# A change to a kernel

A Trainium2 kernel in raw Bass. Each change is traced through the code before it is run; then its result is given, and at the end why.

## The inputs

From the reference program:

~~~python
D_MODEL = 2048
BATCH = 1
SEQ = 256
DEPTH = 2
HEAD_DIM = 64
BLOCK = 128
WINDOW = 128
A_HEADS = D_MODEL // HEAD_DIM
A_KV_HEADS = 4
A_GROUP = A_HEADS // A_KV_HEADS
A_Q_DIM = A_HEADS * HEAD_DIM
A_KV_DIM = A_KV_HEADS * HEAD_DIM
B_HEADS = D_MODEL // HEAD_DIM
B_DIM = B_HEADS * HEAD_DIM
REL_BUCKETS = 32
REL_MAX_DIST = 128
D_FF = 5632
CONV_WIDTH = 3
LN_EPS = 1e-5
ALPHA = (2 * DEPTH) ** 0.25
BETA = (8 * DEPTH) ** -0.25
SCALE = HEAD_DIM ** -0.5
N_A_LAYERS = (DEPTH + 1) // 2
N_B_LAYERS = DEPTH // 2
kernel_name = 'hybrid_swa_sink_fox_convffn_deepnorm'
_drawn_inputs = setup_inputs
def setup_inputs(seed: int = 0) -> dict:
    key = jax.random.key(seed)
    ks = jax.random.split(key, 20)
    nrm = jax.random.normal
    f32 = jnp.float32
    x = nrm(ks[0], (BATCH, SEQ, D_MODEL), f32)
    din = D_MODEL ** -0.5
    a_w_qkv = jnp.concatenate([
        nrm(ks[1], (N_A_LAYERS, D_MODEL, A_Q_DIM), f32) * din,
        nrm(ks[2], (N_A_LAYERS, D_MODEL, A_KV_DIM), f32) * din,
        nrm(ks[3], (N_A_LAYERS, D_MODEL, A_KV_DIM), f32) * (din * BETA)], axis=-1)
    a_w_o = nrm(ks[4], (N_A_LAYERS, A_Q_DIM, D_MODEL), f32) * (A_Q_DIM ** -0.5 * BETA)
    a_sinks = nrm(ks[5], (N_A_LAYERS, A_HEADS), f32) * 0.5
    rel_bias = nrm(ks[6], (REL_BUCKETS, A_HEADS), f32) * 0.5
    b_w_qkvf = jnp.concatenate([
        nrm(ks[7], (N_B_LAYERS, D_MODEL, B_DIM), f32) * din,
        nrm(ks[8], (N_B_LAYERS, D_MODEL, B_DIM), f32) * din,
        nrm(ks[9], (N_B_LAYERS, D_MODEL, B_DIM), f32) * (din * BETA),
        nrm(ks[10], (N_B_LAYERS, D_MODEL, B_HEADS), f32) * (din * 0.5)], axis=-1)
    b_f_bias = 3.0 + 0.5 * nrm(ks[11], (N_B_LAYERS, B_HEADS), f32)
    b_w_o = nrm(ks[12], (N_B_LAYERS, B_DIM, D_MODEL), f32) * (B_DIM ** -0.5 * BETA)
    ffn_w_up = nrm(ks[13], (DEPTH, D_MODEL, 2 * D_FF), f32) * (din * BETA)
    ffn_conv_w = nrm(ks[14], (DEPTH, CONV_WIDTH, 2 * D_FF), f32) * (CONV_WIDTH ** -0.5)
    ffn_conv_b = nrm(ks[15], (DEPTH, 2 * D_FF), f32) * 0.02
    ffn_w_down = nrm(ks[16], (DEPTH, D_FF, D_MODEL), f32) * (D_FF ** -0.5 * BETA)
    ln_g = 1.0 + 0.02 * nrm(ks[17], (DEPTH, 2, D_MODEL), f32)
    ln_b = 0.02 * nrm(ks[18], (DEPTH, 2, D_MODEL), f32)
    return {'x': x, 'a_w_qkv': a_w_qkv, 'a_w_o': a_w_o, 'a_sinks': a_sinks, 'rel_bias': rel_bias,
            'b_w_qkvf': b_w_qkvf, 'b_f_bias': b_f_bias, 'b_w_o': b_w_o,
            'ffn_w_up': ffn_w_up, 'ffn_conv_w': ffn_conv_w, 'ffn_conv_b': ffn_conv_b,
            'ffn_w_down': ffn_w_down, 'ln_g': ln_g, 'ln_b': ln_b}
def setup_inputs(seed=0):
    import zlib
    import numpy as np
    out = dict(_drawn_inputs(seed))
    spreads = {}
    factors = {'a_sinks': 30.76, 'rel_bias': 3.714, 'b_f_bias': 34.2, 'ffn_conv_b': 8.0}
    for name, (base, spread) in spreads.items():
        noise = np.random.default_rng([zlib.crc32(name.encode()), seed]).standard_normal(out[name].shape)
        drawn = base * np.exp(spread * noise) if base else spread * noise
        out[name] = __import__('jax').numpy.asarray(drawn.astype(out[name].dtype))
    for name, factor in factors.items():
        out[name] = (out[name] * factor).astype(out[name].dtype)
    return out
~~~

## The kernel

This version passes the check below. Parts that the changes do not touch are left out, as marked.

~~~python
import math
from contextlib import ExitStack
import concourse.bass as bass
from concourse import mybir
FP32 = mybir.dt.float32
F32R = mybir.dt.float32r
ALU = mybir.AluOpType
ACT = mybir.ActivationFunctionType
P = 128
D = 2048
SEQ = 256
MT = SEQ // P
PLACES = (48, 48, 48, 48)
PLACED = D // P * SEQ + 64
DEPTH = 2
HD = 64
HEADS = D // HD
KV_HEADS = 4
BUCKETS = 32
MAX_DIST = 128
D_FF = 5632
COLS = 512
KT = D // P
FT = D_FF // P
HG = 8
GROUPS = HEADS // HG
UP_PAIRS = D_FF // COLS
OUT_GROUPS = D // COLS
RING = 4
AHEAD = 3
LOW_AHEAD = 2
HALVED = 3
X_PIECES = [slice(0, 2 * P), slice(2 * P, COLS)] + [slice(i * COLS, (i + 1) * COLS) for i in range(1, D // COLS)]
ALPHA = (2 * DEPTH) ** 0.25
SCALE = HD ** -0.5
LN_EPS = 1e-5
DVE_FULL = (0, 1, 2, 4, 6)
FULLS = len(DVE_FULL)
MASKED = -3.0e38
SPAN = 3 * P
SCORES_AT = (1, 7)
TURNED_AT = (5, 11)
VALUES_AT = (7, 13)
KC = KT // 2
FC = FT // 2
CH_A_KV = 0
CH_A_Q = CH_A_KV + KC
CH_O = [CH_A_Q + GROUPS * KC]
CH_UP = [CH_O[0] + OUT_GROUPS * KC]
CH_DOWN = [CH_UP[0] + 2 * UP_PAIRS * KC]
CH_B = CH_DOWN[0] + OUT_GROUPS * FC
# ... lines 52 to 54 left out
CH_END = CH_DOWN[1] + OUT_GROUPS * FC
TURN_A_KV = 0
TURN_A_Q = (2, 0)
TURN_O = [tuple(t + GROUPS // 2 for t in TURN_A_Q)]
TURN_UP = [tuple(t + 2 for t in TURN_O[0])]
TURN_DOWN = [tuple(t + UP_PAIRS for t in TURN_UP[0])]
TURN_B = tuple(t + 2 for t in TURN_DOWN[0])
# ... lines 62 to 64 left out
LATE = KT - KT // GROUPS
OUT_DONE = 2 * KT - KT // GROUPS
WOVEN_OUT = [(i, k) for ks in (range(LATE), range(LATE, KT)) for i in range(2) for k in ks]
def bucket(dist):
    exact = BUCKETS // 2
    if dist < exact:
        return dist
    return min(BUCKETS - 1, exact + int(math.log(dist / exact) / math.log(MAX_DIST / exact) * (BUCKETS - exact)))
class Links:
    def __init__(self, eng, sem):
        self.eng, self.sem, self.base, self.n = eng, sem, 0, 0
    def link(self, ins):
        ins.then_inc(self.sem, 1)
        self.n += 1
        self.eng.wait_ge(self.sem, self.base + self.n)
    def enter(self, i, per):
        self.start, self.per = self.n + (self.base if isinstance(self.base, int) else 0), per
        self.base, self.n = i * per + self.start, 0
    def leave(self, turns):
        assert self.n == self.per, (self.n, self.per)
        self.base, self.n = self.start + turns * self.per, 0
def trunk(nc, x, a_w_qkv, a_w_o, a_sinks, rel_bias, b_w_qkvf, b_f_bias, b_w_o,
          ffn_w_up, ffn_conv_w, ffn_conv_b, ffn_w_down, ln_g, ln_b, out):
    ctx = ExitStack()
    with ctx:
        def sb(name, shape, dt=FP32, where=ctx):
            return where.enter_context(nc.sbuf_tensor(name, shape, dt))
        def sem(name):
            return ctx.enter_context(nc.semaphore(name))
# ... lines 94 to 160 left out
        ps = ctx.enter_context(nc.psum_tensor("ps", [P, 8, COLS], FP32))
        S_BANK, O_BANK, PT_BANK, X_BANK = 4, 6, 7, 4
        FIRST_BANK, AGAIN_BANK = X_BANK + 3, X_BANK + 2
        rel_dram = nc.dram_tensor("rel_by_distance", (HEADS, SPAN), FP32).ap()
        cum_dram = nc.dram_tensor("minus_cumulated_decay", (HEADS, SEQ), FP32).ap()
# ... lines 166 to 196 left out
        probsT_turned = sem("probsT_turned")
        probsT_ready = sem("probsT_ready")
        pv_done = sem("pv_done")
        o_ready = sem("o_ready")
# ... lines 201 to 248 left out
        def k_tiles(w):
            return w.rearrange("(k p) n -> p k n", p=P)
        def bank(s, m):
            return ps[:, 2 * s + m, :]
        half_rows = [slice(0, HD), slice(HD, P)]
        def score_bank(j, idle):
            return (S_BANK, S_BANK + 1, 2 * idle, 2 * idle + 1)[j % 4]
        def turned_bank(j):
            return (PT_BANK, S_BANK, S_BANK + 1, O_BANK)[j % 4]
        def backwards(src):
            return src.rearrange("p (b t) -> p b t", t=P)[:, :, ::-1]
        def shift_bank(t):
            return X_BANK + (t + 1) % 4
        def wait_free(eng, s, turns):
            for m in range(MT):
                eng.wait_ge(acc_free[s][m], turns)
        @block.sync
        def _(sp):
            def load_input(i):
                sp.dma_start(res[:, :, X_PIECES[i]], x[0].rearrange("(m p) d -> p m d", p=P)[:, :, X_PIECES[i]]).then_inc(res_in[i], 16)
            def load_chunk(w, col, b4, loc, c):
                if not (isinstance(b4, int) and 4 * b4 + loc < RING):
                    sp.wait_ge(low_ready, b4 * 4 + (loc - RING + 1))
                sp.dma_start(raw[:, loc % RING], w[:, 2 * c:2 * c + 2, bass.ds(col, COLS)]).then_inc(raw_in[loc % RING], 16)
            def load_group(w, col, b4, loc0, chunks):
                for c in range(chunks):
                    load_chunk(w, col, b4, loc0 + c, c)
# ... lines 276 to 360 left out
            def first_conv_weights(l):
                for h in range(2):
                    wait_free(gp, h, TURN_UP[l][h])
                    gp.tensor_copy(cw[:, h], convcol[:, l, :, h * FT:h * FT + 4]).then_inc(cw_ready, 1)
            def conv_weights(l, n):
                for h in range(2):
                    wait_free(gp, h, n + TURN_UP[l][h])
                    gp.tensor_copy(cw[:, h], convcol[:, l, :, bass.ds(n * 4 + h * FT, 4)]).then_inc(cw_ready, 1)
            def pairs(l, count, loads):
                for i in range(OUT_GROUPS):
                    conv_weights(l, i + 1)
                    scale_piece(l, 0, count, i, i * 32 + (loads + 32))
                with gp.Fori(OUT_GROUPS + 1, UP_PAIRS) as n:
                    conv_weights(l, n)
                return loads + 32 * OUT_GROUPS
# ... lines 376 to 393 left out
                def add_query(a, m):
                    return gp.tensor_tensor(bias[:, :, a:a + P], bias[:, :, a:a + P],
                                            cumq[:, m, bass.ds(n * HG, HG)].unsqueeze(2).to_broadcast([P, HG, P]), ALU.add)
# ... lines 397 to 418 left out
            def load_table(func):
                own.link(act.activation(warm[:, :], ident[:, 0:1], func))
# ... lines 421 to 425 left out
            def split_half(c, a):
                if c == 0 and a == 0:
                    act.wait_ge(raw_half_in, 16)
                else:
                    act.wait_ge(raw_in[c], 16)
                act.activation(w_hi[:, c, a], raw[:, c, a], ACT.Copy).then_inc(high_ready if a else half_high, 1)
            def split(b4, loc):
                if isinstance(b4, int) and 4 * b4 + loc >= CH_END:
                    return
                if isinstance(b4, int) and 4 * b4 + loc < HALVED:
                    split_half(loc, 0)
                    split_half(loc, 1)
                    return
                act.wait_ge(raw_in[loc % RING], b4 * 16 + 16 * (loc // RING + 1))
                if not (isinstance(b4, int) and 4 * b4 + loc < RING):
                    act.wait_ge(chunks_used, b4 * 4 + (loc - RING + 1))
                act.activation(w_hi[:, loc % RING], raw[:, loc % RING], ACT.Copy).then_inc(high_ready, 1)
            def slots(b4, loc0, nk=KT):
                for k in range(nk):
                    if k == nk - 2:
                        split(b4, loc0 + k // 2 + AHEAD)
                    yield k
                    if k % 2 == 0 and k != nk - 2:
                        split(b4, loc0 + k // 2 + AHEAD)
            def split_run(b4, loc0, count):
                while loc0 % 4 and count:
                    split(b4, loc0)
                    loc0, count = loc0 + 1, count - 1
                if count >= 8:
                    with act.Fori(0, count // 4) as i:
                        for c in range(4):
                            split(i + (b4 + loc0 // 4), c)
                    loc0, count = loc0 + count // 4 * 4, count % 4
                for c in range(count):
                    split(b4, loc0 + c)
# ... lines 461 to 486 left out
            def q_copy(s):
                act.activation(qT[:, 0:2, :].rearrange("p a (m t) -> p (a m) t", t=P), backwards(bank(s, 0)), ACT.Copy, scale=SCALE)\
                   .then_inc(acc_free[s][0], 1)
            def turned_copy(dst, s, scale=1.0):
                act.activation(dst[:, 0:2, :], bank(s, 0).rearrange("p (a t) -> p a t", a=2), ACT.Copy, scale=scale)\
                   .then_inc(acc_free[s][0], 1)
            def exponentials(s, hc):
                act.wait_ge(scores_used, hc + s + 1)
                q, j = s // 4, s % 4
                act.activation(prob[:, s % 4, 0:P], prob[:, s % 4, 0:P], ACT.Exp, scale=-1.0, bias=nmax[:, 0, s:s + 1],
                               accum_out=rsum[:, q, 0, j:j + 1])
                act.activation(prob[:, s % 4, P:SPAN], prob[:, s % 4, P:SPAN], ACT.Exp, scale=-1.0, bias=nmax[:, 1, s:s + 1],
                               accum_out=rsum[:, q, 1, j:j + 1]).then_inc(probs_ready, 1)
            def sink_exponentials(q, hc):
                act.wait_ge(sinks_ready, 1)
                for j in range(4):
                    s = 4 * q + j
                    ins = act.activation(esink[:, q, :, j], nmax[:, :, s], ACT.Exp, bias=sinks[:, 0, hc + s:hc + s + 1])
                ins.then_inc(esinks_ready, 1)
            def spread_sums(q, quads):
                act.wait_ge(rden_ready, quads + (q + 1))
                act.wait_ge(oT_turned, quads)
                act.activation(rden_by_row[:, q, :].rearrange("p (j d) -> p j d", d=HD),
                               rden[:, q, :].unsqueeze(2).to_broadcast([P, MT * 4, HD]), ACT.Copy).then_inc(rden_spread, 1)
            def out_high(q, quads, kt, reverse):
                act.wait_ge(oT_ready, quads + (q + 1))
                src = oT[:, q].rearrange("p a t -> p (a t)")
                act.activation(oh[:, bass.ds(kt + 2 * q, 2), :].rearrange("p a (m t) -> p (a m) t", t=P),
                               backwards(src) if reverse else src.rearrange("p (a t) -> p a t", t=P), ACT.Copy).then_inc(oT_high, 1)
# ... lines 516 to 535 left out
            def layer_norm(xi):
                act.wait_ge(var_ready, xi)
                act.activation(sd[:, :], var[:, :], ACT.Sqrt).then_inc(sd_ready, 1)
            def normalise(i):
                cols = slice(i * 2 * P, (i + 1) * 2 * P)
                act.activation(res[:, 0, cols], res[:, 0, cols], ACT.Identity, scale=rstd[:, 2, 0:1],
                               bias=nmr[:, 0:1]).then_inc(z0_ready, 1)
            def norm_and_first(xi, l, s):
                layer_norm(xi)
                act.wait_ge(norm_ready, xi)
                for i in range(2):
                    normalise(i)
                xt_evacuate(xi, l, s, 0)
                for i in range(2, 6):
                    normalise(i)
                xt_evacuate(xi, l, s, 1)
                for i in range(6, KC):
                    normalise(i)
# ... lines 554 to 568 left out
                def turn(n, b4, nk=KT):
                    act.wait_ge(chunks_used, CH_A_Q + n * KC)
                    q_copy(n % 2)
                    for k in slots(b4, 0, nk):
                        attention_slot(k, (n - 1) * HG, (n - 1) * 2, (n - 1) * 4, True)
# ... lines 574 to 613 left out
            def conv(dst, h, l, n, j0, wait_sem, wait_val):
                if j0 == 0:
                    act.wait_ge(chunks_used, n * (2 * KC) + (CH_UP[l] + (h + 1) * KC))
                    act.wait_ge(cw_ready, n * 2 + (l * 2 * UP_PAIRS + h + 1))
                    act.wait_ge(wait_sem, wait_val)
                for j in (j0, j0 + 1):
                    act.activation(dst[:, j, :], ps[:, 2 * h + j // 2, (j % 2) * SEQ:(j % 2 + 1) * SEQ], ACT.Identity,
                                   scale=cw[:, h, 2, j:j + 1], bias=cw[:, h, 3, j:j + 1]).then_inc(conv_started, 1)
            def up_finish(k, l, n):
                if k in (1, 3):
                    conv(cu, 1, l, n, k - 1, hid_low, n + l * UP_PAIRS)
                if k == 9:
                    act.wait_ge(prod_ready, n + (l * UP_PAIRS + 1))
                    act.activation(hid_h[:, bass.ds(n * 4, 4), :], cu[:, :, :], ACT.Copy).then_inc(hid_high, 1)
# ... lines 628 to 685 left out
        def _(dve):
            own = Links(dve, dve_own)
            def split(b4, loc):
                if isinstance(b4, int) and 4 * b4 + loc >= CH_END:
                    return
                if isinstance(b4, int) and 4 * b4 + loc < HALVED:
                    split_half(loc, 0)
                    split_half(loc, 1)
                    return
                dve.wait_ge(high_ready, b4 * 4 + (loc + 1))
                if not (isinstance(b4, int) and 4 * b4 + loc < RING):
                    dve.wait_ge(chunks_used, b4 * 4 + (loc - RING + 1))
                s = loc % RING
                dve.tensor_tensor(w_lo[:, s], raw[:, s], w_hi[:, s].bitcast(FP32), ALU.subtract).then_inc(low_ready, 1)
            def split_half(c, a):
                if a:
                    dve.wait_ge(high_ready, c + 1)
                else:
                    dve.wait_ge(half_high, c + 1)
                dve.tensor_tensor(w_lo[:, c, a], raw[:, c, a], w_hi[:, c, a].bitcast(FP32), ALU.subtract)\
                   .then_inc(low_ready if a else half_low, 1)
            def slots(b4, loc0, nk=KT, after_norm=False):
                for k in range(nk):
                    if k == nk - 2 and not after_norm:
                        split(b4, loc0 + k // 2 + LOW_AHEAD)
                    yield k
                    if k % 2 == 0 and k != nk - 2:
                        split(b4, loc0 + k // 2 + LOW_AHEAD + (1 if after_norm else 0))
            def split_run(b4, loc0, count):
                while loc0 % 4 and count:
                    split(b4, loc0)
                    loc0, count = loc0 + 1, count - 1
                if count >= 8:
                    with dve.Fori(0, count // 4) as i:
                        for c in range(4):
                            split(i + (b4 + loc0 // 4), c)
                    loc0, count = loc0 + count // 4 * 4, count % 4
                for c in range(count):
                    split(b4, loc0 + c)
# ... lines 725 to 742 left out
            def full_tile(l, s, k, b):
                return dve.tensor_scalar(cg[:, k % 4, :], ps[:, b, (k % 2) * SEQ:(k % 2 + 1) * SEQ],
                                         lncol[:, 0, l, s, k:k + 1], lncol[:, 1, l, s, k:k + 1], ALU.mult, ALU.add)
            def first_tile(xi, l, s, k):
                if k == 0:
                    dve.wait_ge(again_turned, xi)
                    full_tile(l, s, 0, AGAIN_BANK).then_inc(first_full, 1)
                else:
                    dve.wait_ge(xt_turned, KC * xi + 1)
                    dve.wait_ge(xt_high, KC * xi + 1)
                    full_tile(l, s, 1, X_BANK).then_inc(xt_full, 1)
            def xt_full_tiles(xi, l, s, g):
                if g >= 2:
                    dve.wait_ge(xt_low, KC * xi + g - 1)
                dve.wait_ge(xt_turned, KC * xi + g + 1)
                full_tile(l, s, 2 * g, X_BANK + g % 4)
                full_tile(l, s, 2 * g + 1, X_BANK + g % 4).then_inc(xt_full, 1)
            def xt_next(xi, l, s, k):
                if k % 2 == 0 and k // 2 + 2 < KC:
                    if k == 0:
                        xt_full_tiles(xi, l, s, 2)
                    xt_evacuate(xi, l, s, k // 2 + 2)
                    if k // 2 + 3 in DVE_FULL:
                        xt_full_tiles(xi, l, s, k // 2 + 3)
            def q_copy(s):
                dve.tensor_scalar(qT[:, 2:4, :].rearrange("p a (m t) -> p (a m) t", t=P), backwards(bank(s, 1)), SCALE, None, ALU.mult)\
                   .then_inc(acc_free[s][1], 1)
            def turned_copy(dst, s, scale=None):
                src = bank(s, 1).rearrange("p (a t) -> p a t", a=2)
                if scale is None:
                    dve.tensor_copy(dst[:, 2:4, :], src).then_inc(acc_free[s][1], 1)
                else:
                    dve.tensor_scalar(dst[:, 2:4, :], src, scale, None, ALU.mult).then_inc(acc_free[s][1], 1)
# ... lines 776 to 790 left out
            def copy_probs(j, hc):
                dve.wait_ge(probsT_turned, hc + (j + 1))
                if j >= 4:
                    dve.wait_ge(pv_done, hc + 4)
                dve.tensor_copy(probT[:, j % 4, :], ps[:, turned_bank(j), 0:SPAN]).then_inc(probsT_ready, 1)
            def one_over_sums(q, hc, sink):
                dve.wait_ge(probs_ready, hc + 4 * (q + 1))
                if sink:
                    dve.wait_ge(esinks_ready, hc // 4 + q + 1)
                d = rsum[:, q].rearrange("p m j -> p (m j)")
                if sink:
                    own.link(dve.tensor_tensor(den[:, q, :], d, esink[:, q].rearrange("p m j -> p (m j)"), ALU.add))
                    d = den[:, q, :]
                dve.reciprocal(rden[:, q, :], d).then_inc(rden_ready, 1)
            def out_copy(q, hc, quads):
                dve.wait_ge(oT_low, quads)
                dve.wait_ge(pv_done, hc + 4 * (q + 1))
                dve.tensor_copy(oT[:, q], ps[:, O_BANK, :].rearrange("p (a t) -> p a t", t=SEQ)).then_inc(o_ready, 1)
            def out_norm(q, quads):
                dve.wait_ge(oT_turned, quads + (q + 1))
                dve.wait_ge(o_ready, quads + (q + 1))
                dve.tensor_tensor(oT[:, q], ps[:, S_BANK + q, :].rearrange("p (a t) -> p a t", t=SEQ), oT[:, q],
                                  ALU.mult).then_inc(oT_ready, 1)
            def out_low(q, quads, kt, reverse):
                dve.wait_ge(oT_high, quads + (q + 1))
                at = bass.ds(kt + 2 * q, 2)
                src = oT[:, q].rearrange("p a t -> p (a t)")
                dve.tensor_tensor(ol[:, at, :].rearrange("p a (m t) -> p (a m) t", t=P),
                                  backwards(src) if reverse else src.rearrange("p (a t) -> p a t", t=P),
                                  oh[:, at, :].bitcast(FP32).rearrange("p a (m t) -> p (a m) t", t=P), ALU.subtract).then_inc(oT_low, 1)
# ... lines 821 to 861 left out
            def out_residual(l, n):
                s = (n + 1) % 2
                used = CH_O[l] + (OUT_DONE // 2 if n == 0 else (n + 1) * KC)
                return residual(s, TURN_O[l][s] + n // 2, used, n, 8 * l, 3 * l + 1 if n == OUT_GROUPS - 1 else 0)
            def out_projection(l):
                for n in range(2, OUT_GROUPS):
                    out_residual(l, n - 1)
                    for k in slots(CH_O[l] // 4, n * KC):
                        pass
                return out_residual(l, OUT_GROUPS - 1)
# ... lines 872 to 884 left out
            def normalise(i):
                cols = slice(i * 2 * P, (i + 1) * 2 * P)
                dve.tensor_scalar(res[:, 1, cols], res[:, 1, cols], rstd[:, 2, 1:2], nmr[:, 1:2], ALU.mult, ALU.add)\
                   .then_inc(z1_ready, 1)
# ... lines 889 to 923 left out
                def turn(n, b4, nk=KT):
                    dve.wait_ge(chunks_used, CH_A_Q + n * KC)
                    q_copy(n % 2)
                    for k in slots(b4, 0, nk):
                        attention_slot(k, (n - 1) * HG, (n - 1) * 2, (n - 1) * 4, n - 1, True, n % 2)
                        if k == OUT_DONE:
                            out_residual(0, 0)
# ... lines 931 to 994 left out
            def conv(dst, h, l, n, j0):
                dve.wait_ge(conv_started, n * 8 + (l * 8 * UP_PAIRS + 4 * h + j0 + 2))
                for tap in (1, 0):
                    for j in (j0, j0 + 1):
                        lag = 2 - tap
                        src = ps[:, 2 * h + j // 2, (j % 2) * SEQ:(j % 2 + 1) * SEQ - lag]
                        last = dve.scalar_tensor_tensor(dst[:, j, lag:SEQ], src, cw[:, h, tap, j:j + 1], dst[:, j, lag:SEQ],
                                                        ALU.mult, ALU.add)
                        if tap == 0 and j0 == 2:
                            last.then_inc(acc_free[h][j - 2], 1)
                    if tap == 1:
                        own.link(last)
            def up_finish(k, l, n):
                if k in (3, 5):
                    conv(cu, 1, l, n, k - 3)
                if k == 7:
                    wait_free(dve, 1, n + (TURN_UP[l][1] + 1))
                    dve.wait_ge(silu_done, n + (l * UP_PAIRS + 1))
                    dve.tensor_tensor(cu[:, :, :], cu[:, :, :], cg[:, :, :], ALU.mult).then_inc(prod_ready, 1)
                if k == 11:
                    dve.wait_ge(hid_high, n + (l * UP_PAIRS + 1))
                    at = bass.ds(n * 4, 4)
                    dve.tensor_tensor(hid_l[:, at, :], cu[:, :, :], hid_h[:, at, :].bitcast(FP32), ALU.subtract).then_inc(hid_low, 1)
            def gains(n):
                dve.wait_ge(full_in, 16)
                cols = slice(n * COLS, (n + 1) * COLS)
                for m in range(MT):
                    last = dve.tensor_tensor(res[:, m, cols], res[:, m, cols], gain[:, cols], ALU.mult)
                return last
            def mlp(l):
                def turn(n, b4, first=False):
                    for k in slots(b4, 0, after_norm=first):
                        if first:
                            xt_next(1 + 2 * l, l, 0, k)
                        else:
                            up_finish(k, l, n - 1)
                    for k in slots(b4, KC):
                        if k in (3, 5):
                            conv(cg, 0, l, n, k - 3)
# ... lines 1034 to 1088 left out
        def _(pe):
            def product(s, turn, k, nk, lh, ll, slot, tile0=None, tiles=range(MT)):
                for m in tiles:
                    if k == 0:
                        pe.wait_ge(acc_free[s][m], turn)
                    rows = slice(m * P, (m + 1) * P)
                    o = bank(s, m)
                    pe.matmul(o, lh[:, k, rows], w_lo[:, slot, k % 2, :], start=(k == 0), stop=False)
                    pe.matmul(o, ll[:, k, rows], w_hi[:, slot, k % 2, :], start=False, stop=False)
                    last = pe.matmul(o, lh[:, k, rows], w_hi[:, slot, k % 2, :], start=False, stop=(k == nk - 1))
                    if k == nk - 1 and m == 0 and tile0:
                        last.then_inc(tile0, 1)
                return last
            layer = [0]
            def turned_product(s, turn, k, slot):
                xh, xl = xhs[layer[0]], xls[layer[0]]
                for j in range(4):
                    if k == 0 and j % 2 == 0:
                        pe.wait_ge(acc_free[s][j // 2], turn)
                    cols = slice(j * P, (j + 1) * P)
                    o = ps[:, 2 * s + j // 2, (j % 2) * SEQ:(j % 2 + 1) * SEQ]
                    pe.matmul(o, w_lo[:, slot, k % 2, cols], xh[:, k, :], start=(k == 0 and j % 2 == 0), stop=False,
                              skip_group_check=True)
                    pe.matmul(o, w_hi[:, slot, k % 2, cols], xl[:, k, :], start=False, stop=False, skip_group_check=True)
                    last = pe.matmul(o, w_hi[:, slot, k % 2, cols], xh[:, k, :], start=False, stop=(k == KT - 1),
                                     skip_group_check=True)
                return last
            def turned_first(s, turn, slot, xi):
                xh, xl = xhs[xi], xls[xi]
                def parts(w, xs, start=False):
                    for j in range(4):
                        if start and j % 2 == 0:
                            pe.wait_ge(acc_free[s][j // 2], turn)
                        pe.matmul(ps[:, 2 * s + j // 2, (j % 2) * SEQ:(j % 2 + 1) * SEQ], w[:, slot, 0, j * P:(j + 1) * P],
                                  xs[:, 0, :], start=start and j % 2 == 0, stop=False, skip_group_check=True)
                pe.wait_ge(first_high, xi)
                parts(w_lo, xh, True)
                parts(w_hi, xh)
                pe.wait_ge(first_low, xi)
                parts(w_hi, xl)
            def turned_group(s, turn, b4, loc0, before=None, xi=0):
                for k in range(KT):
                    loc = loc0 + k // 2
                    if k % 2 == 0:
                        if before:
                            before(k // 2)
                        pe.wait_ge(low_ready, b4 * 4 + (loc + 1))
                    if xi and k == 0:
                        turned_first(s, turn, loc % RING, xi)
                        yield k
                        continue
                    last = turned_product(s, turn, k, loc % RING)
                    if k % 2 == 1:
                        last.then_inc(chunks_used, 1)
                    yield k
            def group(s, turn, b4, loc0, lh, ll, nk=KT, before=None, tile0=None):
                for k in range(nk):
                    loc = loc0 + k // 2
                    if k % 2 == 0:
                        if before:
                            before(k // 2)
                        pe.wait_ge(low_ready, b4 * 4 + (loc + 1))
                    if tile0 is last_tile0 and k >= nk - 2:
                        if k == nk - 1:
                            for m in range(MT):
                                for kk in (k - 1, k):
                                    last = product(s, turn, kk, nk, lh, ll, loc % RING, tile0, (m,))
                    else:
                        last = product(s, turn, k, nk, lh, ll, loc % RING, tile0)
                    if k % 2 == 1:
                        last.then_inc(chunks_used, 1)
                    yield k
            def keep_clock(us, b=X_BANK + 3):
                for _ in range(round(us / 0.427)):
                    pe.matmul(ps[:, b, 0:2 * P], ident[:, :], ident[:, :].unsqueeze(1).to_broadcast([P, 2, P]),
                              start=True, stop=True)
            def narrow_product():
                xh = xhs[layer[0]]
                pe.matmul(ps[0:32, X_BANK + 3, 0:SEQ], xh[:, 0, 0:32], xh[:, 0, :], start=True, stop=True)
            def xt_turn(xi, g):
                if xi == 0:
                    pe.wait_ge(res_in[g if g < 2 else g // 2 + 1], 16)
                else:
                    pe.wait_ge(z0_ready, KC * (xi - 1) + g + 1)
                    pe.wait_ge(z1_ready, KC * (xi - 1) + g + 1)
                for a in range(2):
                    k = 2 * g + a
                    b = X_BANK + g % 4
                    if k == 0:
                        b = FIRST_BANK
                    for m in range(MT):
                        last = pe.transpose(ps[:, b, a * SEQ + m * P:a * SEQ + (m + 1) * P],
                                            res[:, m, k * P:(k + 1) * P], ident[:, :])
                    if xi and k == 0:
                        last.then_inc(first_turned, 1)
                        for m in range(MT):
                            last = pe.transpose(ps[:, AGAIN_BANK, m * P:(m + 1) * P], res[:, m, 0:P], ident[:, :])
                        last.then_inc(again_turned, 1)
                    if not xi and k == 0:
                        last.then_inc(x0_turned, 1)
                last.then_inc(xt_turned, 1)
            def halved_product(k):
                c, a = k // 2, k % 2
                for lh, w, x_sem, x_count, w_sem in ((xhs[0], w_hi, xt_high, c + 1, high_ready if a else half_high),
                                                     (xls[0], w_hi, xt_low, c + 1, None),
                                                     (xhs[0], w_lo, None, 0, low_ready if a else half_low)):
                    if x_sem and k == 0:
                        x_sem, x_count = (x0_high if x_sem is xt_high else x0_low), 1
                    if x_sem:
                        pe.wait_ge(x_sem, x_count)
                    if w_sem:
                        pe.wait_ge(w_sem, c + 1)
                    for m in range(MT):
                        last = pe.matmul(bank(0, m), lh[:, k, m * P:(m + 1) * P], w[:, c, a, :],
                                         start=(k == 0 and w_sem is half_high), stop=False)
                return last
            def first_group():
                keep_clock(1.3, 2)
                xt_turn(0, 0)
                keep_clock(0.4, 2)
                for m in range(MT):
                    pe.wait_ge(acc_free[0][m], TURN_A_KV)
                for k in range(KT):
                    c = k // 2
                    if c < HALVED:
                        last = halved_product(k)
                    else:
                        if k % 2 == 0:
                            pe.wait_ge(xt_low, c + 1)
                            pe.wait_ge(low_ready, CH_A_KV + c + 1)
                        last = product(0, TURN_A_KV, k, KT, xhs[0], xls[0], c % RING)
                    if k % 2 == 1:
                        last.then_inc(chunks_used, 1)
                    if k == 0:
                        xt_turn(0, 1)
                    if k % 2 == 1 and k // 2 + 2 < KC:
                        xt_turn(0, k // 2 + 2)
            def x_ready(xi):
                def before(c):
                    if c == 0:
                        keep_clock(3.4)
                        xt_turn(xi, 0)
                        xt_turn(xi, 1)
                        if xi:
                            return
                    pe.wait_ge(xt_low, KC * xi + c + 1)
                return before
            def x_next(xi, k):
                if k == 0:
                    if xi:
                        pe.wait_ge(xt_low, KC * xi + 1)
                    xt_turn(xi, 2)
                if k % 2 == 0 and k // 2 + 3 < KC:
                    xt_turn(xi, k // 2 + 3)
            def turn_tok(s, turn, source_free, source_turns):
                wait_free(pe, source_free, source_turns)
                wait_free(pe, s, turn)
                for j in range(4):
                    for m in range(MT):
                        last = pe.transpose(ps[:, 2 * s + j // 2, (j % 2) * SEQ + m * P:(j % 2) * SEQ + (m + 1) * P],
                                            tok[:, m, j * P:(j + 1) * P], ident[:, :])
                last.then_inc(tok_turned, 1)
            def scores(q, hc, quads, kv, first_waits, idle):
                if q == 0:
                    first_waits()
                    pe.wait_ge(oT_low, quads)
                else:
                    pe.wait_ge(scores_used, hc + 4)
                    pe.wait_ge(probsT_ready, hc + 4)
                for i in (2 * q, 2 * q + 1):
                    kt = i if kv is None else kv
                    for lo, hi, qs, ks in ((0, P, slice(0, P), slice(0, P)), (P, SPAN, slice(P, SEQ), slice(0, SEQ))):
                        for c in range(2):
                            last = pe.matmul(ps[:, score_bank(2 * i + c, idle), lo:hi], qT[half_rows[c], i, qs], kT[half_rows[c], kt, ks],
                                             start=True, stop=True)
                    last.then_inc(scores_ready, 2)
            def turn_probs(j, hc, quads):
                pe.wait_ge(probs_ready, hc + (j + 1))
                if turned_bank(j) == O_BANK:
                    pe.wait_ge(o_ready, quads + j // 4)
                for b in range(3):
                    last = pe.transpose(ps[:, turned_bank(j), b * P:(b + 1) * P], prob[:, j % 4, b * P:(b + 1) * P], ident[:, :])
                last.then_inc(probsT_turned, 1)
            def times_values(i, hc, quads, kv):
                if i % 2 == 0:
                    pe.wait_ge(o_ready, quads + i // 2)
                pe.wait_ge(probsT_ready, hc + 2 * (i + 1))
                at = i % 2 * SEQ
                for m, lo, hi in ((0, 0, SEQ), (1, SEQ, SPAN)):
                    for c in range(2):
                        j = 2 * i + c
                        cols = (j if kv is None else kv) * HD
                        last = pe.matmul(ps[half_rows[c], O_BANK, at + m * P:at + SEQ], vv[:, m, cols:cols + HD],
                                         probT[:, j % 4, lo:hi], start=(m == 0), stop=(m == 1), skip_group_check=True)
                last.then_inc(pv_done, 2)
            def turn_sums(q, quads):
                pe.wait_ge(rden_spread, quads + (q + 1))
                for a in range(2):
                    for m in range(MT):
                        last = pe.transpose(ps[:, S_BANK + q, a * SEQ + m * P:a * SEQ + (m + 1) * P],
                                            rden_by_row[:, q, (2 * m + a) * P:(2 * m + a + 1) * P], ident[:, :])
                last.then_inc(oT_turned, 1)
            def attention_slot(k, hc, quads, kv, first_waits, idle):
                for q in range(2):
                    if k == TURNED_AT[q]:
                        for j in range(4):
                            turn_probs(4 * q + j, hc, quads)
                    if k == SCORES_AT[q]:
                        scores(q, hc, quads, kv, first_waits, idle)
                if k == VALUES_AT[0]:
                    for i in (0, 1):
                        times_values(i, hc, quads, kv)
                if k == VALUES_AT[1]:
                    pe.wait_ge(scores_used, hc + HG)
                    pe.wait_ge(probsT_ready, hc + HG)
                    turn_sums(0, quads)
                    turn_sums(1, quads)
                    for i in (2, 3):
                        times_values(i, hc, quads, kv)
            def out_pair(l):
                for slot, (i, k) in enumerate(WOVEN_OUT):
                    s = (i + 1) % 2
                    if slot == 0:
                        pe.wait_ge(oT_low, 2 * GROUPS * l + 2 * (GROUPS - 2))
                    if i == 0 and k in (LATE - 4, LATE - 2):
                        pe.wait_ge(oT_low, 2 * GROUPS * l + 2 * (GROUPS - 2) + (k - (LATE - 4)) // 2 + 1)
                    if i == 0 and k in (LATE, LATE + 2):
                        pe.wait_ge(oT_low, 2 * GROUPS * l + 2 * (GROUPS - 1) + (k - LATE) // 2 + 1)
                    if i == 1 and k == 0:
                        pe.wait_ge(scores_used, (l + 1) * HEADS)
                    if slot % 2 == 0:
                        pe.wait_ge(low_ready, CH_O[l] + slot // 2 + 1)
                    last = product(s, TURN_O[l][s], k, KT, oh, ol, (slot // 2) % RING)
                    if slot % 2 == 1:
                        last.then_inc(chunks_used, 1)
                    yield slot
            def mixer_a():
                first_group()
                for k in turned_group(1, TURN_A_Q[1], CH_A_Q // 4, 0):
                    if k == 1:
                        turn_tok(0, TURN_A_KV + 1, 0, TURN_A_KV + 1)
                    if k == 5:
                        pe.wait_ge(par_in, 96)
                        rows = cg[:, :, :].rearrange("p m (a b) -> p (m a) b", b=P)
                        pe.transpose(ps[:, X_BANK, 0:P], cu[:, 0, 0:P], ident[:, :]).then_inc(par_turned, 1)
                        for l in range(DEPTH):
                            for w in range(4):
                                last = pe.transpose(ps[:, X_BANK + 1 + l, w * 2 * FT:(w + 1) * 2 * FT],
                                                    rows[0:2 * FT, 4 * l + w, :], ident[0:2 * FT, 0:2 * FT])
                            last.then_inc(par_turned, 1)
                pe.wait_ge(par_ready, 5)
                def woven(k, n):
                    def first_waits():
                        wait_free(pe, n % 2, TURN_A_Q[n % 2] + (n + 1) // 2)
                        wait_free(pe, 0, TURN_A_KV + 2)
                    attention_slot(k, (n - 1) * HG, (n - 1) * 2, n - 1, first_waits, n % 2)
                for n in range(1, GROUPS):
                    for k in turned_group((n + 1) % 2, TURN_A_Q[(n + 1) % 2] + n // 2, (CH_A_Q + n * KC) // 4, 0):
                        woven(k, n)
                for k in out_pair(0):
                    woven(k, GROUPS)
            def mixer_b():
                t0, t1 = TURN_B
                layer[0] = 2
                xh, xl = xhs[2], xls[2]
                def woven(k, n, n_idle=1):
                    def first_waits():
                        wait_free(pe, 1, n + t1)
                        wait_free(pe, 0, n * 2 + t0)
                    attention_slot(k, (n + (GROUPS - 1)) * HG, (n + (GROUPS - 1)) * 2, None, first_waits, n_idle)
                def turn(n, b4, first=False):
                    for k in turned_group(0, n * 2 + t0, b4, 0, before=x_ready(2) if first else None, xi=2 if first else 0):
                        if first:
                            x_next(2, k)
                        else:
                            woven(k, n)
                    if first:
                        pe.wait_ge(wf_low, 1)
                        o = ps[0:2 * HEADS, 6, 0:SEQ]
                        for k in range(KT):
                            both = wf2[:, k, :, :].rearrange("p c h -> p (c h)")
                            pe.matmul(o, both, xl[:, k, :], start=(k == 0), stop=False)
                            last = pe.matmul(o, both, xh[:, k, :], start=False, stop=(k == KT - 1))
                        last.then_inc(fz_done, 1)
                    if not first:
                        narrow_product()
                    for k in turned_group(1, n + t1, b4, KC):
                        pass
                    for k in group(0, n * 2 + (t0 + 1), b4, 2 * KC, xh, xl, tile0=v_tile0):
                        if first and k == 2:
                            pe.wait_ge(cum_ready, 1)
                            for m in range(MT):
                                last = pe.transpose(ps[:, 7, m * HEADS:(m + 1) * HEADS], fs[7][:, m * P:(m + 1) * P],
                                                    ident[0:HEADS, 0:HEADS])
                            last.then_inc(cum_turned, 1)
                turn(0, CH_B // 4, first=True)
                with pe.Fori(0, GROUPS - 1) as i:
                    turn(i + 1, i * (3 * KC // 4) + (CH_B + 3 * KC) // 4)
                for k in out_pair(1):
                    woven(k, GROUPS, 0)
            def out_projection(l):
                for i in range(2, OUT_GROUPS):
                    for k in group((i + 1) % 2, TURN_O[l][(i + 1) % 2] + 1, CH_O[l] // 4, i * KC, oh, ol,
                                   tile0=last_tile0 if i == OUT_GROUPS - 1 else None):
                        pass
            def mlp(l):
                t0, t1 = TURN_UP[l]
                layer[0] = 1 + 2 * l
                def turn(n, b4, first=False):
                    for k in turned_group(0, n + t0, b4, 0, before=x_ready(1 + 2 * l) if first else None,
                                          xi=1 + 2 * l if first else 0):
                        if first:
                            x_next(1 + 2 * l, k)
                    if first:
                        narrow_product()
                    for k in turned_group(1, n + t1, b4, KC):
                        pass
                turn(0, CH_UP[l] // 4, first=True)
                with pe.Fori(0, UP_PAIRS - 1) as i:
                    turn(i + 1, i * (2 * KC // 4) + (CH_UP[l] + 2 * KC) // 4)
                with pe.Fori(0, OUT_GROUPS // 2) as n:
                    for i in range(2):
                        for k in group(i, n + TURN_DOWN[l][i], n * (2 * FC // 4) + CH_DOWN[l] // 4, i * FC, hid_h, hid_l, FT,
                                       tile0=last_tile0 if i == 1 else None,
                                       before=lambda c: pe.wait_ge(hid_low, UP_PAIRS * (l + 1) - (1 if c < FC - 2 else 0))
                                       if c in (0, FC - 2) else None):
                            pass
            pe.wait_ge(ident_ready, 1)
            mixer_a()
            for l in range(DEPTH):
                if l == 1:
                    mixer_b()
                out_projection(l)
                mlp(l)
            pe.wait_ge(rows_low, 2)
            keep_clock(3.4)
            pe.wait_ge(coef_ready, 2)
            for m in range(MT):
                last = pe.transpose(ps[:, X_BANK, m * P:(m + 1) * P], coef[:, m, :], ident[:, :])
            last.then_inc(coef_turned, 1)
            pe.wait_ge(coefT_ready, 1)
            for t in range(MT * OUT_GROUPS):
                i, m = t // MT, t % MT
                if t >= 4:
                    pe.wait_ge(fin_ready, t - 3)
                o = ps[:, shift_bank(t), :]
                mine, cols = coefT[:, m * P:(m + 1) * P], slice(i * COLS, (i + 1) * COLS)
                pe.matmul(o, mine, rows_lo[:, cols], start=True, stop=False)
                pe.matmul(o, mine, rows_hi[:, cols], start=False, stop=True).then_inc(shift_ready, 1)
_INS = ['x', 'a_w_qkv', 'a_w_o', 'a_sinks', 'rel_bias', 'b_w_qkvf', 'b_f_bias', 'b_w_o',
        'ffn_w_up', 'ffn_conv_w', 'ffn_conv_b', 'ffn_w_down', 'ln_g', 'ln_b']
_OUTS = [((1, 256, 2048), 'float32')]
def kernel(**inputs):
    import numpy as _np
    import concourse.bacc as _bacc
    from concourse import mybir as _mybir
    from concourse.bass_utils import run_bass_kernel_spmd as _run
    nc = _bacc.Bacc("TRN2", target_bir_lowering=False, num_devices=1)
    arrays, args = {}, []
    for name in _INS:
        a = _np.ascontiguousarray(inputs[name])
        arrays[f"in_{name}_dram"] = a
        args.append(nc.dram_tensor(f"in_{name}_dram", a.shape, _mybir.dt.from_np(a.dtype), kind="ExternalInput").ap())
    for i, (shape, dtype) in enumerate(_OUTS):
        dt = _mybir.dt.from_np(_np.dtype(dtype))
        args.append(nc.dram_tensor(f"out_{i}_dram", shape, dt, kind="ExternalOutput").ap())
    trunk(nc, *args)
    r = _run(nc, [arrays], core_ids=[0])
    got = tuple(r.results[0][f"out_{i}_dram"] for i in range(len(_OUTS)))
    return got[0]
~~~

## The check

Each version is built for the chip and then run in the instruction-level simulator with its race detector on. The run must end, and the outputs must be finite and agree with the reference within bounds. A version can fail by a data race, a semaphore race, a deadlock, NaN or inf, wrong values, a read of memory that it has not written, or a refusal by the build. The simulator fills memory that was never written with NaN and refuses most reads of bytes that still belong to an earlier tile. The race detector takes semaphore waits and drains, with what follows from them, as order. Queue order serves between TensorE's matmuls and transposes, except in the row-tile case below; on another engine it does not order a compute instruction's write after an earlier compute instruction's read, whatever the distance. It also counts as data races, when nothing orders them, two engines on one PSUM bank and 32-partition quadrant, reads included; two matmuls from different row tiles of one tiling mode into one bank and quadrant; and two Pool instructions in which different Q7 cores both read or both write the same 16 partitions, the cores being counted from each operand's start partition. A wait on an engine's compute instruction covers its earlier compute instructions. Most reads of SBUF or PSUM bytes last written under another tensor's name are refused, padding included.

## Change 1, to the kernel above

~~~diff
--- before.py
+++ after.py
@@ -1293,11 +1293,12 @@
                     if k == TURNED_AT[q]:
                         for j in range(4):
                             turn_probs(4 * q + j, hc, quads)
+                    if k == VALUES_AT[0] and q == 1:
+                        pe.wait_ge(probsT_ready, hc + 4)
+                        for i in (0, 1):
+                            times_values(i, hc, quads, kv)
                     if k == SCORES_AT[q]:
                         scores(q, hc, quads, kv, first_waits, idle)
-                if k == VALUES_AT[0]:
-                    for i in (0, 1):
-                        times_values(i, hc, quads, kv)
                 if k == VALUES_AT[1]:
                     pe.wait_ge(scores_used, hc + HG)
                     pe.wait_ge(probsT_ready, hc + HG)
~~~

### Trace

1. The diff has one function, the TensorE `attention_slot`.
 - Added inside the `q` loop: under `k == VALUES_AT[0] and q == 1`, `pe.wait_ge(probsT_ready, hc + 4)` followed by `times_values(i, ...)` for i = 0, 1. It touches bank `O_BANK` (6), `probT`, `vv`, `o_ready`, `probsT_ready` and `pv_done`.
 - Removed after the `q` loop: the same two `times_values` calls.
 - Unchanged text: `scores(q, ...)`, which now stands behind the new block.

2. Which calls happen at which slot? `SCORES_AT = (1, 7)`, `TURNED_AT = (5, 11)`, `VALUES_AT = (7, 13)`. k = 1: `scores(0)`. k = 5: `turn_probs(0..3)`. k = 7, q = 0: nothing. k = 7, q = 1: formerly `scores(1)` then values 0 and 1, now values 0 and 1 then `scores(1)`. k = 11: `turn_probs(4..7)`. k = 13: sums, then values 2 and 3. The condition holds once per head group, so `pv_done` still gains 2 + 2 at k = 7 and its totals are unchanged. The change is a swap plus one wait.

3. The moved values used to stand behind the waits of `scores(1)`: `scores_used >= hc + 4` and `probsT_ready >= hc + 4`. Does dropping them expose bank 6? `turned_bank(3)` is `O_BANK`, so VectorE's `copy_probs(3)` reads `ps[:, 6, 0:SPAN]`. `times_values(0)` alone waits only for `hc + 2`, which would leave that read open. The new wait for `hc + 4` covers copies j = 0..3, because each `copy_probs` increments by one on one engine. With hc = 0 the value 4 means that j = 3 has been copied. Bank 6 is free of that reader.

4. Does bank 6 have another reader, the previous group's `out_copy(1)`? `times_values(0)` waits `o_ready >= quads`, and `turn_probs(3)` at k = 5 already waited `o_ready >= quads + 3 // 4 = quads`. For mixer_a n = 2, quads = 2: both out copies of the first group are finished. Closed by that wait.

5. Is `scores_used >= hc + 4` needed by the values? They read `vv[:, m, cols]` and `probT[:, j % 4]`, and write bank 6. None of these is a score bank (4, 5, 2·idle, 2·idle + 1). `vv` and its source accumulators are guarded by `first_waits()` in `scores(0)` at k = 1, earlier on the same queue. `scores(1)` still carries its own `scores_used` wait before it overwrites banks 4, 5 and the idle pair.

6. `scores(1)` overwrites banks 4 and 5, which held the turned probabilities of j = 1, 2. It keeps `probsT_ready >= hc + 4`, so those copies precede it, as before.

7. Could some engine have leaned on `pv_done >= hc + 4` to cover the matmuls of `scores(1)`, now issued afterwards? Printed waiters: `copy_probs(j >= 4)` waits for it but also for `probsT_turned >= hc + j + 1`, and those transposes come at k = 11, after `scores(1)`. `out_copy(0)` reads only bank 6 and writes `oT[:, 0]`. The score banks are released to readers by `scores_ready`, incremented by `scores` itself. The body of `reduce_scores` is left out; the printed counters give it no reason to use `pv_done`. `q_copy` overwrites `qT` only after `chunks_used` of the whole group, past k = 7.

8. Suppose `out_copy(0)` reads bank 6 while TensorE runs `scores(1)`. For j = 4..7 the banks are 4, 5, 2·idle, 2·idle + 1; with n = 1, idle = 1: 4, 5, 2, 3. The concurrent `turned_product` writes banks 0 and 1. Bank 6 is next written by `turn_probs(7)` at k = 11, behind `o_ready >= quads + 1`. No shared bank.

9. Row tiles: score matmuls contract over 64 partitions, `half_rows[c]`, at row tiles 0 and 64, and each c has its own bank. Values contract over all 128 partitions and write column halves of bank 6. The swap brings no differently row-tiled write into bank 6, and its earlier writers are the full-height transposes of k = 5.

10. Can the order deadlock? The values wait for `o_ready >= quads` (already passed at k = 5) and `probsT_ready >= hc + 4`. The latter was demanded by `scores(1)` at the same queue place, so nothing new must occur before `scores(1)`. VectorE's copies 0..3 need `probsT_turned` up to `hc + 4`, all issued at k = 5; none needs scores 4..7, provided the partly unseen VectorE `attention_slot` met the old wait, which was identical. `pv_done` merely arrives sooner.

11. Other instances: in mixer_b, hc for n = 1 is 32 and quads is 8, with the same relations. In `out_pair`, slot 7 uses s = 1 (banks 2, 3) and idle = 0 in both mixers, so `scores(1)` writes 4, 5, 0, 1. The waits there run alike. Slots 16 and up never match 7.

12. Weighing: the data read by each matmul is unchanged, and so are the counts. The riskiest access is the earlier write of bank 6 against `copy_probs(3)`, closed by the added `pe.wait_ge(probsT_ready, hc + 4)`. What remains unseen is whether a left-out line relies on `pv_done` covering `scores(1)`; no printed line does. The forecast is that the version passes.

Verdict before the run: it passes the check (chance of passing: 95 in 100).

### Result

The version passed the check. It also gave the right result on a Trainium2 chip.

## Why change 1 passed

A near version failed with a data race:

~~~text
PsumBankConflict: PSUM bank conflict (core 0): PE WRITE(ps) and the earlier DVE READ(ps) both use PSUM bank 6, partitions 0-31, and nothing orders them: the earlier instruction is DVE instruction #65 and engine PE is only synchronized with DVE instructions through #63.
Prior Instruction I-3748 : DVE TensorCopy wait:S[probsT_turned]>=4 out=[dt.float32@probT_set+1152:[[1536, 128], [1, 384]]] in=[dt.float32@ps_set+3072:[[4096, 128], [1, 384]]]  update:S[probsT_ready]++1
[cut]
~~~

From that version to this one:

~~~diff
--- before.py
+++ after.py
@@ -1295,4 +1295,5 @@
                             turn_probs(4 * q + j, hc, quads)
                     if k == VALUES_AT[0] and q == 1:
+                        pe.wait_ge(probsT_ready, hc + 4)
                         for i in (0, 1):
                             times_values(i, hc, quads, kv)
~~~

The swap puts `times_values(0)` and `times_values(1)` ahead of `scores(1)`, so they lose its `pe.wait_ge(probsT_ready, hc + 4)`. Both write `O_BANK`, bank 6. `turned_bank(3)` is also bank 6, where VectorE's `copy_probs(3)` still reads `ps[:, turned_bank(j), 0:SPAN]`. `times_values(0)` itself waits only for `hc + 2`, that is copies j = 0 and 1. The added `pe.wait_ge(probsT_ready, hc + 4)` covers j = 2 and 3 before the first write.

The near version lacks only that line. Its message names a DVE TensorCopy with `probsT_turned` >= 4, `probT` offset 1152 = 3 × 384 and `ps` offset 3072 = 6 × 512: `copy_probs(3)` with hc = 0. That copy is #65, while PE is ordered only through #63, which is copy j = 1 as `hc + 2` gives. The PE write is likely the first matmul of `times_values(0)`; the message does not name its id.

The rule, in the check and in the Trainium skill's PSUM page, is that two engines must not touch one bank and quadrant unordered. The skill says that such a collision on the chip raises an error and can return wrong data; the near version on a chip is not run. Other waits survive: `scores(1)` keeps `scores_used` and `probsT_ready`, and `o_ready >= quads` was passed at k = 5.

The trace in hindsight. The forecast was right. Step 3 decided it: it found bank 6 shared with `copy_probs(3)`, saw that `hc + 2` leaves that read open, and closed it with the added wait. The near version's message confirms that pair.

Recounted: banks 4, 5, 2, 3 for idle = 1 and 4, 5, 0, 1 in `out_pair`; hc = 32 and quads = 8 for `mixer_b` at n = 1; `turn_probs(7)` waits for `o_ready >= quads + 1`.

Step 7 rested on the left-out `reduce_scores`, step 10 on VectorE's partly unseen `attention_slot`, and step 5 on unseen writers of `vv`. The passing run settles these doubts for the checker, and the chip run gave the right result.

To carry over. When matmuls are moved ahead of a block on the same queue, list the waits in that block and check whether the moved code's own semaphore counts still cover every reader of the PSUM bank it writes, here the fourth copy and not only the second.
